# A change to a kernel

A Trainium2 kernel in Tile. Each change is traced through the code before it is run; then its result is given, and at the end why.

## The inputs

From the reference program:

~~~python
D_MODEL = 1024
BATCH = 1
SEQ = 1024
DEPTH = 1
CHUNK = 64
Q_BLOCK = 128
FOX_HEADS = 8
FOX_HEAD_DIM = 64
FOX_WIDTH = FOX_HEADS * FOX_HEAD_DIM
DIFF_HEADS = 4
DIFF_HEAD_DIM = 64
DIFF_V_DIM = 2 * DIFF_HEAD_DIM
DIFF_WIDTH = DIFF_HEADS * DIFF_V_DIM
N_BRANCH = 2
IN_COLS = 3 * FOX_WIDTH + FOX_HEADS + 3 * DIFF_WIDTH + N_BRANCH * D_MODEL
N_GROUPS = 4
EXPERTS_PER_GROUP = 8
N_EXPERTS = N_GROUPS * EXPERTS_PER_GROUP
TOP_K_EXPERT = 2
D_EXPERT = D_MODEL // 2
MOE_BLOCK = 128
EPS = 1e-6
kernel_name = "fox_diffattn_hiermoe_hybrid_block"
_drawn_inputs = setup_inputs
def setup_inputs(seed: int = 0) -> dict:
    key = jax.random.key(seed)
    ks = jax.random.split(key, 24)
    n = jax.random.normal
    f = jnp.float32
    L = DEPTH
    return {
        "x": n(ks[0], (BATCH, SEQ, D_MODEL), f),
        "g_mix": 1.0 + 0.01 * n(ks[1], (L, D_MODEL), f),
        "w_in": n(ks[2], (L, D_MODEL, IN_COLS), f) * D_MODEL ** -0.5,
        "b_fgate": 1.0 + 0.5 * n(ks[3], (L, FOX_HEADS), f),
        "b_gate": 0.1 * n(ks[4], (L, N_BRANCH * D_MODEL), f),
        "lam_q1": 0.1 * n(ks[5], (L, DIFF_HEAD_DIM), f),
        "lam_k1": 0.1 * n(ks[6], (L, DIFF_HEAD_DIM), f),
        "lam_q2": 0.1 * n(ks[7], (L, DIFF_HEAD_DIM), f),
        "lam_k2": 0.1 * n(ks[8], (L, DIFF_HEAD_DIM), f),
        "g_subln": 1.0 + 0.01 * n(ks[9], (L, DIFF_V_DIM), f),
        "w_pa": n(ks[10], (L, FOX_WIDTH, D_MODEL), f) * FOX_WIDTH ** -0.5,
        "w_pb": n(ks[11], (L, DIFF_WIDTH, D_MODEL), f) * DIFF_WIDTH ** -0.5,
        "w_o": n(ks[12], (L, D_MODEL, D_MODEL), f) * D_MODEL ** -0.5,
        "g_moe": 1.0 + 0.01 * n(ks[13], (L, D_MODEL), f),
        "w_group": n(ks[14], (L, D_MODEL, N_GROUPS), f) * D_MODEL ** -0.5,
        "b_group": 0.01 * n(ks[15], (L, N_GROUPS), f),
        "w_expert": n(ks[16], (L, D_MODEL, N_EXPERTS), f) * D_MODEL ** -0.5,
        "b_expert": 0.01 * n(ks[17], (L, N_GROUPS, EXPERTS_PER_GROUP), f),
        "w1": n(ks[18], (L, N_EXPERTS, D_MODEL, D_EXPERT), f) * D_MODEL ** -0.5,
        "w3": n(ks[19], (L, N_EXPERTS, D_MODEL, D_EXPERT), f) * D_MODEL ** -0.5,
        "w2": n(ks[20], (L, N_EXPERTS, D_EXPERT, D_MODEL), f) * D_EXPERT ** -0.5,
        "g_final": 1.0 + 0.01 * n(ks[21], (D_MODEL,), f),
    }
def setup_inputs(seed=0):
    import zlib
    import numpy as np
    out = dict(_drawn_inputs(seed))
    spreads = {}
    factors = {'g_mix': 2.918,
     'lam_q1': 8.0,
     'g_subln': 4.982,
     'g_moe': 2.984,
     'b_group': 8.0,
     'b_expert': 5.699,
     'g_final': 5.491}
    for name, (base, spread) in spreads.items():
        noise = np.random.default_rng([zlib.crc32(name.encode()), seed]).standard_normal(out[name].shape)
        drawn = base * np.exp(spread * noise) if base else spread * noise
        out[name] = __import__('jax').numpy.asarray(drawn.astype(out[name].dtype))
    for name, factor in factors.items():
        out[name] = (out[name] * factor).astype(out[name].dtype)
    return out
~~~

## The kernel

This version passes the check below. Parts that the changes do not touch are left out, as marked.

~~~python
import math
from contextlib import ExitStack
import concourse.bass as bass
import concourse.tile as tile
from concourse import mybir
from concourse._compat import with_exitstack
F32 = mybir.dt.float32
F32R = mybir.dt.float32r
BF16 = mybir.dt.bfloat16
I32 = mybir.dt.int32
AF = mybir.ActivationFunctionType
OP = mybir.AluOpType
AX = mybir.AxisListType
PSUM = bass.MemoryType.PSUM
S = 1024
D = 1024
NT = S // 128
KC = D // 128
FOX_H = 8
DIFF_H = 4
N_EXP = 32
# ... lines 22 to 29 left out
CAP = 96
# ... lines 31 to 35 left out
def split(nc, hi, lo, src, scale=None):
# ... lines 37 to 39 left out
    else:
        nc.scalar.activation(hi, src, AF.Copy, scale=scale)
        nc.vector.scalar_tensor_tensor(lo, src, scale, f32(hi), op0=OP.mult, op1=OP.subtract)
class Block:
    def __init__(self, ctx, tc, a):
        self.ctx, self.tc, self.nc, self.a = ctx, tc, tc.nc, a
    def pool(self, st, name, bufs=1, **kw):
        return st.enter_context(self.tc.tile_pool(name=name, bufs=bufs, reuse_waits="tile", **kw))
# ... lines 48 to 63 left out
    def constants_late(self):
# ... lines 65 to 69 left out
        nc.vector.tensor_scalar(self.cmask, jp, 0.0, NEG, op0=OP.is_gt, op1=OP.mult)
        self.before = c.tile([128, 128], BF16, name="before")
        nc.vector.tensor_scalar(self.before, jp, 0.0, None, op0=OP.is_gt)
# ... lines 73 to 81 left out
        nc.vector.tensor_scalar(self.bgate, self.bgate, 0.5, None, op0=OP.mult)
        nc.vector.tensor_scalar(self.gsub, self.gsub, 1.0 - LAM_INIT, None, op0=OP.mult)
        self.nlam = c.tile([128, 1], F32, name="nlam")
        with ExitStack() as st:
# ... lines 86 to 90 left out
            for i in range(2):
                nc.vector.scalar_tensor_tensor(lt[:, 2 * i], lt[:, 2 * i], 1.0, lt[:, 2 * i + 1],
                                               op0=OP.mult, op1=OP.mult, accum_out=ls[:, i:i + 1])
# ... lines 94 to 100 left out
    def rstd(self, pool, ss, n, tag, q=128):
        nc = self.nc
        m = pool.tile([q, 1], F32, name=tag + "m")
        nc.vector.tensor_scalar(m, ss, 1.0 / n, EPS, op0=OP.mult, op1=OP.add)
# ... lines 105 to 107 left out
    def stage_z1(self):
        nc, a = self.nc, self.a
        self.vscr_f = self.dram("vscr_f", [S, FOX_H, 128], F32)
        self.vscr_d = self.dram("vscr_d", [S, DIFF_H, 256], F32)
        self.ffall = self.cst.tile([128, NT, FOX_H], F32, name="ffall")
        with ExitStack() as st:
# ... lines 114 to 117 left out
            gm = gp.tile([128, D], F32, name="gm")
            W, X = {}, {}
            def load_x(t):
                X[t] = xp.tile([128, D], F32, name="xt", bufs=4)
                nc.sync.dma_start(X[t], a["x"][0, t * 128:(t + 1) * 128])
# ... lines 123 to 138 left out
            def norm(t):
                xt = X.pop(t)
                h = xp.tile([128, D], F32, name="h")
                ss = xp.tile([128, 1], F32, name="ss")
                nc.scalar.activation(h, xt, AF.Square, accum_out=ss)
                r = self.rstd(xp, ss, D, "r1")
                nc.vector.scalar_tensor_tensor(h, xt, r, gm, op0=OP.mult, op1=OP.mult)
# ... lines 146 to 191 left out
    def stage_forget(self, p, pp):
        nc = self.nc
        self.fscr = self.dram("fscr", [FOX_H, S], F32)
# ... lines 195 to 212 left out
        t1 = p.tile([8, S], F32, name="t1")
        for hb in range(2):
# ... lines 215 to 222 left out
            nc.vector.scalar_tensor_tensor(t1[:, c], ps[0:8], -1.0, t1[:, c], op0=OP.mult, op1=OP.subtract)
        nc.sync.dma_start(self.fscr, t1)
        yield
    def z2_setup(self, st):
        self.qscr_f = self.dram("qscr_f", [FOX_H, 128, S], F32)
        self.kscr_f = self.dram("kscr_f", [FOX_H, 128, S], F32)
        self.qscr_d = self.dram("qscr_d", [2 * DIFF_H, 128, S], F32)
        self.kscr_d = self.dram("kscr_d", [2 * DIFF_H, 128, S], F32)
        self.gscr = self.dram("gscr", [2 * D, S], F32)
        p = self.pool(st, "ht", side="right")
        self.hT = [p.tile([128, KC, S], F32R, name=f"ht{i}") for i in range(2)]
# ... lines 234 to 246 left out
    def z2_pieces(self, chunks):
        ahead = self.z2_weights(chunks[0][0])
        for i, c in enumerate(chunks):
            w = ahead
            for m in self.z2_chunk(*c, *w):
                yield
                if m == KC and i + 1 < len(chunks):
                    ahead = self.z2_weights(chunks[i + 1][0])
    def fill(self, n):
        self.owed += n
        while self.owed >= 1:
            self.owed -= 1
            next(self.pieces_z2, None)
    def z2_chunk(self, c0, kind, scr, j, hi, lo):
        nc = self.nc
        m = 0
        for hb in range(2):
# ... lines 264 to 276 left out
            else:
                sl = self.szp.tile([128, 512], F32, name="sl")
                split(nc, sh.bitcast(F32R), sl.bitcast(F32R), ps, 0.125 if kind == "q" else None)
                for i in range(2):
                    nc.sync.dma_start(scr[j + i, 0:64, tk], sh[64 * i:64 * i + 64])
                    nc.sync.dma_start(scr[j + i, 64:128, tk], sl[64 * i:64 * i + 64])
# ... lines 283 to 290 left out
    def att_setup(self, st):
        nc = self.nc
        self.oscr = [self.dram(f"oscr{s}", [D, S], F32) for s in range(2)]
# ... lines 294 to 304 left out
    def scores(self, Q, Qx, K, i, bias, mask):
# ... lines 306 to 308 left out
        t = self.tp.tile([128, S], F32, name="te")
        nm = None
        for c0 in range(0, n, 512):
# ... lines 312 to 320 left out
            nc.vector.tensor_tensor_reduce(out=t[:, c0:c0 + v], in0=ps[:, :v], in1=bias[:, c0:c0 + v], scale=-1.0,
                                           scalar=3.0e38 if nm is None else nm, op0=OP.add, op1=OP.min, accum_out=m)
# ... lines 323 to 340 left out
    def load_k(self, ks, h, hb):
        n = (hb + 1) * 512
        k = self.kp.tile([128, S], F32R, name="kk")
# ... lines 344 to 362 left out
    def pipeline(self, steps):
        prev = due = None
        self.late = []
        for fill, step in steps:
# ... lines 367 to 372 left out
            if prev:
                prev[0]()
# ... lines 375 to 377 left out
                due = prev[1]
            prev = scores
        prev[0]()
        for product in (due, prev[1]):
# ... lines 382 to 386 left out
    def fox_steps(self, h):
        nc = self.nc
        s = {}
        def step(i, fill):
            hb, n = i // 4, (i + 1) * 128
            if i == 0:
                s["K"] = self.load_k(self.kscr_f, h, 1)
                s["nF"] = self.bp.tile([128, S], F32, name="nF")
# ... lines 395 to 405 left out
            nc.vector.tensor_scalar(e[:, :n], e[:, :n], rs, None, op0=OP.mult)
# ... lines 407 to 410 left out
            def product():
                PT, V, q = s.pop(("PT", i - 1)), s["V"], slice(i % 4 * 128 - 128, i % 4 * 128 + 128)
# ... lines 413 to 423 left out
    def diff_bias(self):
        nc = self.nc
        self.bscr = self.dram("bscr", [DIFF_H, 128, S], F32)
        with ExitStack() as st:
            p = self.pool(st, "db")
            di = p.tile([128, S], I32, name="di")
            nc.gpsimd.iota(di, pattern=[[1, S]], base=-(S - 128), channel_multiplier=-1)
            dist = p.tile([128, S], F32, name="dist")
            nc.vector.tensor_copy(dist, di)
            nc.scalar.activation(dist, dist, AF.Abs)
            nc.vector.memset(dist[0:64, S - 64:], -NEG)
            b = p.tile([128, S], F32, name="db")
            for h in range(DIFF_H):
                nc.vector.tensor_scalar(b, dist, -(2.0 ** (-8.0 / DIFF_H * (h + 1))), None, op0=OP.mult)
                nc.sync.dma_start(self.bscr[h], b)
    def diff_steps(self, h):
        nc = self.nc
        s = {}
        def step(i, fill):
            hb, n = i // 4, (i + 1) * 128
            if i == 0:
                s["K"] = [self.load_k(self.kscr_d, 2 * h + c, 1) for c in range(2)]
                s["bias"] = self.bp.tile([128, S], F32, name="nF")
# ... lines 447 to 450 left out
            if i == 0:
                s["V"] = []
                for p in range(2):
# ... lines 454 to 456 left out
                    s["V"].append(v)
            po, rsum = s[hb]
            e1, r1 = self.scores(*s["Q"][0], s["K"][0], i, s["bias"][:, S - n:], False)
            fill(0.3)
            e2, r2 = self.scores(*s["Q"][1], s["K"][1], i, s["bias"][:, S - n:], False)
            cf = self.sp.tile([128, 1], F32, name="cf")
            nc.vector.reciprocal(cf, r2)
            nc.vector.scalar_tensor_tensor(cf, cf, self.nlam, r1, op0=OP.mult, op1=OP.mult)
            nc.vector.tensor_scalar(rsum[:, i % 4:i % 4 + 1], r1, r1, EPS, op0=OP.mult, op1=OP.mult)
            nc.vector.scalar_tensor_tensor(e1[:, :n], e2[:, :n], cf, e1[:, :n], op0=OP.mult, op1=OP.add)
# ... lines 467 to 470 left out
            def product():
                PT, V, q = s.pop(("PT", i - 1)), s["V"], slice(i % 4 * 128 - 128, i % 4 * 128 + 128)
# ... lines 473 to 480 left out
    def diff_norm(self, h, hb, po, rsum):
# ... lines 482 to 487 left out
        def factors():
# ... lines 489 to 491 left out
            ms = self.sp.tile([128, 4], F32, name="ms")
            nc.vector.scalar_tensor_tensor(ms, pr[:, 0:4], 1.0 / 128, rsum, op0=OP.mult, op1=OP.add)
            rc = self.sp.tile([128, 4], F32, name="rc")
            nc.gpsimd.tensor_tensor(rc, ms, self.mhalf[:, 0:4], op=OP.pow)
            rb.append(rc)
# ... lines 497 to 511 left out
    def proj_setup(self, sa, sb, sw):
        nc, a = self.nc, self.a
        self.x2 = self.dram("x2", [S, D], F32)
        self.h2 = self.dram("h2", [S, D], F32)
        self.ys = self.dram("ys", [2 * S, D], F32)
        self.rpsum = self.pool(sb, "ppt", 1, space=PSUM)
        self.ptb = self.rpsum.tile([CAP, 2 * N_EXP], F32, name="ptb")
# ... lines 519 to 524 left out
        self.gmoe = cp.tile([128, D], F32, name="gmoe")
        nc.sync.dma_start(self.gmoe, self.bcast(a["g_moe"]))
        wr = self.wroute = cp.tile([128, KC, N_GRP + N_EXP], F32, name="wr")
# ... lines 528 to 530 left out
        for nh in range(2):
            wop = self.pool((sb, sw)[nh], f"wo{nh}", 1, side="right")
            self.wo.append([wop.tile([128, KC, 512], F32R, name=f"wo{s}") for s in range(2)])
# ... lines 534 to 536 left out
        nc.vector.tensor_tensor(wr, wr, gcol.unsqueeze(2).to_broadcast([128, KC, N_GRP + N_EXP]), op=OP.mult)
        br = self.broute = cp.tile([128, N_GRP + N_EXP], F32, name="br")
# ... lines 539 to 564 left out
    def branches(self, hb):
# ... lines 566 to 572 left out
        Y = self.Y = [self.yp.tile([128, KC, 512], F32R, name=f"y{s}") for s in range(2)]
        for j in range(KC):
            hi, lo = self.bw.pop(j, None) or self.branch_weights(j)
            g = self.tpp.tile([128, 2, 512], F32, name="g")
            for b in range(2):
                nc.sync.dma_start(g[:, b], self.gscr[b * D + j * 128:b * D + (j + 1) * 128, tk])
            for b in range(2):
# ... lines 580 to 584 left out
                nc.vector.scalar_tensor_tensor(g[:, b], g[:, b], 1.0, ps, op0=OP.add, op1=OP.mult)
            nc.vector.tensor_add(g[:, 0], g[:, 0], g[:, 1])
            split(nc, Y[0][:, j], Y[1][:, j], g[:, 0], 0.5)
            if hb == 0:
                self.load_wo(j)
    def out_proj(self, t, nh, xt, before):
        nc, a = self.nc, self.a
        Y, wo = self.Y, self.wo[1 - nh]
# ... lines 593 to 595 left out
        for k in range(KC):
            if before and k in (3, 6):
                next(before, None)
            nc.tensor.matmul(ps, Y[0][:, k, q], wo[0][:, k], start=(k == 0), stop=False)
            nc.tensor.matmul(ps, Y[0][:, k, q], wo[1][:, k], start=False, stop=False)
            nc.tensor.matmul(ps, Y[1][:, k, q], wo[0][:, k], start=False, stop=(k == KC - 1))
        nc.vector.tensor_add(xt[:, n], ps, xt[:, n])
    def tile_norm(self, t, xt):
# ... lines 604 to 611 left out
        yield
        h = self.xpp.tile([128, D], F32, name="h2t")
        ss = self.xpp.tile([128, 1], F32, name="ss2")
        nc.vector.tensor_tensor_reduce(out=h, in0=xt, in1=xt, scale=1.0, scalar=0.0, op0=OP.mult, op1=OP.add, accum_out=ss)
        r = self.rstd(self.xpp, ss, D, "r2")
        pl = self.rpsum.tile([128, N_GRP + N_EXP], F32, name="pl")
        for k in range(KC):
            nc.tensor.matmul(pl, hT[:, k], self.wroute[:, k], start=(k == 0), stop=(k == KC - 1))
        lg = self.xpp.tile([128, N_GRP + N_EXP], F32, name="lg")
        nc.vector.scalar_tensor_tensor(lg, pl, r, self.broute, op0=OP.mult, op1=OP.add)
        nc.sync.dma_start(self.x2[rows], xt)
        with self.tc.issue_after(self.pow.ins):
            nc.gpsimd.tensor_tensor(h.rearrange("q (k p) -> q p k", k=KC), xt.rearrange("q (p k) -> q p k", k=KC),
                                    self.gmoe.rearrange("q (p k) -> q p k", k=KC), op=OP.mult)
        nc.scalar.activation(h, h, AF.Copy, scale=r)
        nc.sync.dma_start(self.h2[rows], h)
        if t < NT // 2:
            for i in range(4):
                self.ys_clear(4 * t + i)
        routed = self.route_tile(t, lg)
        yield
        self.place_tile(t, *routed)
    def route_setup(self):
        nc = self.nc
        p = self.rp = self.pool(self.ctx, "route")
        self.tbl_o = self.dram("tbl_o", [CAP * N_OVF, 2], F32)
        fill = p.tile([CAP, 2 * N_OVF], F32, name="fill")
        nc.vector.memset(fill, 0.0)
        nc.sync.dma_start(self.tbl_o.rearrange("(s e) c -> s (e c)", e=N_OVF), fill)
        self.io32 = p.tile([128, 32], F32, name="io32")
        nc.gpsimd.iota(self.io32, pattern=[[1, 32]], base=0, channel_multiplier=0, allow_small_or_imprecise_dtypes=True)
        self.rev32 = p.tile([128, 32], F32, name="rev32")
        nc.vector.tensor_scalar(self.rev32, self.io32, -1.0, 1000.0, op0=OP.mult, op1=OP.add)
        self.tok2 = p.tile([128, NT, 2], F32, name="tok2")
        nc.gpsimd.iota(self.tok2, pattern=[[128, NT], [S, 2]], base=0, channel_multiplier=1,
                       allow_small_or_imprecise_dtypes=True)
        self.yroom = p.tile([128, D], F32, name="ylast")
        self.ylast = self.yroom[:CAP]
        nc.gpsimd.memset(self.yroom, 0.0)
        self.pos = p.tile([128, NT, 2], F32, name="pos")
        self.eid = p.tile([128, NT, 2], F32, name="eid")
        self.rec = p.tile([128, NT, 2, 2], F32, name="rec")
        self.prev = p.tile([128, NT + 1, 32], BF16, name="prev")
        nc.vector.memset(self.prev[:, 0], 0.0)
        nc.vector.tensor_scalar(self.tok2, self.tok2, -PAD_ID, None, op0=OP.add)
        self.scattered = []
    def first_of(self, p, x, mx, n, tag):
        nc = self.nc
        c = p.tile([128, 32], F32, name=tag + "c")
        nc.vector.scalar_tensor_tensor(c[:, :n], x, mx, self.rev32[:, :n], op0=OP.is_equal, op1=OP.mult)
        mi = p.tile([128, 1], F32, name=tag + "i")
        nc.vector.reduce_max(mi, c[:, :n], axis=AX.X)
        return c[:, :n], mi
    def route_tile(self, t, lg):
        nc, p = self.nc, self.rwork
        gl, el = lg[:, 0:4], lg[:, 4:36]
        gm = p.tile([128, 1], F32, name="gm")
        nc.vector.reduce_max(gm, gl, axis=AX.X)
        gc, gi = self.first_of(p, gl, gm, 4, "g")
        pen = p.tile([128, 4], F32, name="pen")
        nc.vector.tensor_scalar(pen, gc, gi, NEG, op0=OP.not_equal, op1=OP.mult)
        em = p.tile([128, 4, 8], F32, name="em")
        nc.vector.tensor_tensor(em, el.rearrange("p (g e) -> p g e", g=4),
                                pen.unsqueeze(2).to_broadcast([128, 4, 8]), op=OP.add)
        x = em.rearrange("p g e -> p (g e)")
        v, oh, ix = [], [], []
        for k in range(2):
            mx = p.tile([128, 1], F32, name=f"v{k}")
            nc.vector.reduce_max(mx, x, axis=AX.X)
            c, mi = self.first_of(p, x, mx, 32, f"e{k}")
            o = p.tile([128, 32], F32, name=f"oh{k}")
            nc.vector.tensor_scalar(o, c, mi, None, op0=OP.is_equal)
            v.append(mx)
            oh.append(o)
            ix.append(mi)
            if k == 0:
                x2 = p.tile([128, 32], F32, name="em2")
                nc.vector.scalar_tensor_tensor(x2, o, NEG, x, op0=OP.mult, op1=OP.add)
# ... lines 690 to 701 stand in the diff
        gs = p.tile([128, 1], F32, name="gs")
        nc.scalar.activation(ge, gl, AF.Exp, bias=ngm, accum_out=gs)
        nv = p.tile([128, 1], F32, name="nv")
        nc.vector.tensor_scalar(nv, v[0], -1.0, None, op0=OP.mult)
        e2 = p.tile([128, 1], F32, name="e2")
        nc.scalar.activation(e2, v[1], AF.Exp, bias=nv)
        den = p.tile([128, 1], F32, name="den")
# ... lines 709 to 720 stand in the diff
        pp = self.rpsum.tile([128, 32], F32, name="pp")
        nc.tensor.matmul(pp, self.onesb, self.prev[:, t], start=True, stop=False)
        nc.tensor.matmul(pp, self.before, sel, start=False, stop=True)
        for k in range(2):
            j = p.tile([128, 32], F32, name="junk")
            nc.vector.scalar_tensor_tensor(j, pp, 1.0, oh[k], op0=OP.mult, op1=OP.mult,
                                           accum_out=self.pos[:, t, k:k + 1])
        for k in range(2):
            os = p.tile([128, CAP], F32, name="os")
            nc.vector.tensor_scalar(os, self.jcol[:, :CAP], self.pos[:, t, k:k + 1], None, op0=OP.is_equal)
            nc.tensor.matmul(self.ptb, os, rv[k].rearrange("p e c -> p (e c)"), start=(t == 0 and k == 0),
                             stop=(t == NT - 1 and k == 1))
    def tiles(self, order, after=None):
        steps, fresh, X = iter(()), False, {}
        firsts = [o for o in order if o[1] == 0]
        for t, nh in order:
            if nh == 0:
                X[t] = self.x2p.tile([128, D], F32, name="x2t") if t < NT // 2 else self.fx[t]
                self.nc.sync.dma_start(X[t], self.a["x"][0, t * 128:(t + 1) * 128])
            self.out_proj(t, nh, X[t], steps if fresh else None)
            fresh = False
            if after and (t, nh) == firsts[-1]:
                after()
            if nh == 1:
                for _ in steps:
                    pass
                steps, fresh = self.tile_norm(t, X[t]), True
        for _ in steps:
            pass
    def scatter_rows(self, tbl, idx, t, n):
        for k in range(2):
            d = self.nc.gpsimd.indirect_dma_start(
                out=tbl, out_offset=bass.IndirectOffsetOnAxis(ap=idx[:, k:k + 1], axis=0),
                in_=self.rec[:, t, k], in_offset=None, bounds_check=n - 1, oob_is_err=False)
            for o in self.scattered:
                self.tc.declare_no_dep(d.ins, o.ins, reason="no two tokens share a slot")
            self.scattered.append(d)
    def slots(self):
        nc, p = self.nc, self.rp
        tb = self.ptb.rearrange("s (e c) -> s e c", c=2)
        fi = self.rwork.tile([CAP, N_EXP], F32, name="sf")
        nc.vector.tensor_scalar(fi, tb[:, :, 0], float(S) - PAD_ID, -float(S), op0=OP.is_ge, op1=OP.mult)
        self.gi = p.tile([CAP, N_EXP], I32, name="sg")
        nc.vector.scalar_tensor_tensor(self.gi, tb[:, :, 0], PAD_ID, fi, op0=OP.add, op1=OP.add)
        self.yi = p.tile([CAP, N_EXP], I32, name="sy")
        nc.vector.tensor_scalar(self.yi, tb[:, :, 0], PAD_ID, None, op0=OP.add)
        self.wt = p.tile([CAP, N_EXP], F32, name="sw")
        self.slots_done = nc.vector.tensor_copy(self.wt, tb[:, :, 1])
    def overflow_slots(self, p, pp):
        nc = self.nc
        ps = pp.tile([128, 32], F32, name="mpt")
        nc.tensor.matmul(ps, self.onesb, self.prev[:, NT], start=True, stop=True)
        M = (S - 1) // CAP
        thr = p.tile([128, M], F32, name="othr")
        nc.gpsimd.iota(thr, pattern=[[CAP, M]], base=CAP, channel_multiplier=0, allow_small_or_imprecise_dtypes=True)
        bno = p.tile([1, N_OVF], F32, name="obno")
        nc.gpsimd.iota(bno, pattern=[[1, N_OVF]], base=0, channel_multiplier=0, allow_small_or_imprecise_dtypes=True)
        cnt = p.tile([128, 32], F32, name="cnt")
        nc.vector.tensor_copy(cnt, ps)
        wk = self.yroom[:, :672]
        gt = wk[:, :32 * M].rearrange("p (e m) -> p e m", m=M)
        nc.vector.tensor_tensor(gt, cnt.unsqueeze(2).to_broadcast([128, 32, M]),
                                thr.unsqueeze(1).to_broadcast([128, 32, M]), op=OP.is_gt)
        sums = []
        for i in range(2):
            sums.append(p.tile([128, 48], F32, name=f"osum{i}"))
            nc.gpsimd.memset(sums[i][:, :16], 0.0)
        nb = p.tile([128, 32], F32, name="nb")
        nc.vector.reduce_sum(nb, gt, axis=AX.X)
        nc.vector.tensor_copy(sums[0][:, 16:], nb)
        for i, d in enumerate((1, 2, 4, 8, 16)):
            a, b = sums[i % 2], sums[1 - i % 2]
            nc.vector.tensor_add(b[:, 16:], a[:, 16:], a[:, 16 - d:48 - d])
        inc = sums[1][:, 16:]
        ob = p.tile([128, 32], F32, name="ob")
        nc.vector.tensor_sub(ob, inc, nb)
        bl = p.tile([1, N_OVF + 1], F32, name="bl")
        le = wk[0:1].rearrange("p (b e) -> p b e", e=32)
        nc.vector.tensor_tensor(le, inc[0:1].unsqueeze(1).to_broadcast([1, N_OVF, 32]),
                                bno.unsqueeze(2).to_broadcast([1, N_OVF, 32]), op=OP.is_le)
        nc.vector.reduce_sum(bl[:, :N_OVF], le, axis=AX.X)
        nc.vector.tensor_scalar(bl[:, :N_OVF], bl[:, :N_OVF], float(N_EXP - 1), None, op0=OP.min)
# ... lines 803 to 805 left out
        pos, eid = [x.rearrange("p t k -> p (t k)") for x in (self.pos, self.eid)]
        oh = wk[:, :512].rearrange("p (t e) -> p t e", e=32)
        nc.vector.tensor_tensor(oh, self.io32.unsqueeze(1).to_broadcast([128, 2 * NT, 32]),
                                eid.unsqueeze(2).to_broadcast([128, 2 * NT, 32]), op=OP.is_equal)
        nc.vector.tensor_tensor(oh, oh, ob.unsqueeze(1).to_broadcast([128, 2 * NT, 32]), op=OP.mult)
        oo = p.tile([128, 2 * NT], F32, name="oo_")
        nc.vector.reduce_sum(oo, oh, axis=AX.X)
        po = p.tile([128, 2 * NT], F32, name="po_")
        nc.vector.tensor_scalar(po, pos, -float(CAP), float(N_OVF), op0=OP.add, op1=OP.mult)
# ... lines 815 to 818 left out
        nc.vector.reduce_sum(gs, ge, axis=AX.X)
        nc.vector.scalar_tensor_tensor(po, gs, 1.0 - float(CAP * N_OVF), po, op0=OP.mult, op1=OP.add)
        nc.vector.tensor_add(oo, oo, po)
        big = p.tile([128, 2 * NT], F32, name="big")
        nc.vector.tensor_scalar(big, pos, float(CAP), 1.0e6, op0=OP.is_lt, op1=OP.mult)
# ... lines 824 to 831 left out
    def slot(self, keep=False):
        p, i = self.free.pop(0)
        if not keep:
            self.free.append((p, i))
        return p.tile([128, 2 * D], F32, name=f"mraw{i}")
    def add_slots(self, st, n):
        p = self.pool(st, "mwr")
        self.free = [(p, i) for i in range(n)] + self.free
    def expert_piece(self, e, i):
        wi, s = divmod(i, 2)
        shape = [128, 4, D_EXP] if wi < 2 else [128, 2, D]
        raw = self.slot().rearrange("p (k n) -> p k n", k=shape[1])
        src = self.a[("w1", "w3", "w2")[wi]][0, ORDER[e] if isinstance(e, int) else e].rearrange("(p c) n -> p c n", p=128)
        d = self.nc.sync.dma_start(raw, src[:, s * shape[1]:(s + 1) * shape[1]])
        if len(self.loads) >= 3:
            self.tc.add_manual_dep(d.ins, self.loads[-3].ins.name, mybir.DependencyInfo(
                mybir.DependencyClass.Sync, mybir.DependencyReason.DATA), reason="few loads in flight")
        self.loads.append(d)
        return raw, shape
    def expert_split(self, raw, shape):
        nc = self.nc
        out = []
        for c in range(2):
            h = shape[1] // 2
            src = raw[:, c * h:(c + 1) * h]
            hi = self.wh.tile([128, D], F32R, name="mhi").rearrange("p (k n) -> p k n", k=h)
            lo = self.wh.tile([128, D], F32R, name="mlo").rearrange("p (k n) -> p k n", k=h)
            split(nc, hi, lo, src)
            out += [(hi[:, j], lo[:, j]) for j in range(h)]
        return out
    def expert_gather(self, X, gi):
        self.nc.gpsimd.indirect_dma_start(out=X, out_offset=None, in_=self.h2,
                                          in_offset=bass.IndirectOffsetOnAxis(ap=gi, axis=0),
                                          bounds_check=S - 1, oob_is_err=False)
    def expert_x(self, X):
        nc = self.nc
        XT = [self.xp.tile([128, KC, CAP], F32R, name=f"XT{s}") for s in range(2)]
        for k in range(0, KC, 4):
            pt = self.pt.tile([128, 4, CAP], F32, name="mpt")
            for j in range(4):
                nc.tensor.transpose(pt[:, j], X[:, (k + j) * 128:(k + j + 1) * 128], self.ident[:CAP, :CAP])
            split(nc, XT[0][:, k:k + 4], XT[1][:, k:k + 4], pt)
        return XT
    def expert_up(self, XT, w, m=0, mid=None):
        nc = self.nc
        ps = self.pab.tile([CAP, D_EXP], F32, name=f"m{m}", bufs=2 - m)
        for k in range(KC):
            if mid and k == 6:
                mid()
            hi, lo = w[k // 4][k % 4]
            nc.tensor.matmul(ps, XT[0][:, k], hi, start=(k == 0), stop=False)
            nc.tensor.matmul(ps, XT[0][:, k], lo, start=False, stop=False)
            nc.tensor.matmul(ps, XT[1][:, k], hi, start=False, stop=(k == KC - 1))
        return ps
    def expert_gated(self, a, b):
        nc = self.nc
        g = self.xp.tile([CAP, D_EXP], F32, name="mg", bufs=1)
        gp = g.rearrange("c (k p) -> c p k", k=4)
        nc.scalar.activation(gp, a.rearrange("c (p k) -> c p k", k=4), AF.Silu)
        self.last_mul = nc.vector.tensor_mul(gp, b.rearrange("c (p k) -> c p k", k=4), gp)
        return g
    def expert_g(self, g):
        nc = self.nc
        GT = [self.xp.tile([128, 4, CAP], F32R, name=f"GT{s}", bufs=1) for s in range(2)]
        pt = self.pt.tile([128, 4, CAP], F32, name="mpt")
        for j in range(4):
            nc.tensor.transpose(pt[:, j], g[:, j * 128:(j + 1) * 128], self.ident[:CAP, :CAP])
        split(nc, GT[0], GT[1], pt)
        return GT
    def expert_down(self, GT, w, wt, xs=None):
        nc = self.nc
        y = None if xs is not None else self.xp.tile([CAP, D], F32, name="my", bufs=1)
        ps = [self.py.tile([CAP, 512], F32, name="mpy") for _ in range(2)]
        for k in range(4):
            hi, lo = w[k // 2][k % 2]
            for n in range(2):
                nn = slice(n * 512, (n + 1) * 512)
                nc.tensor.matmul(ps[n], GT[0][:, k], hi[:, nn], start=(k == 0), stop=False)
                nc.tensor.matmul(ps[n], GT[0][:, k], lo[:, nn], start=False, stop=False)
                nc.tensor.matmul(ps[n], GT[1][:, k], hi[:, nn], start=False, stop=(k == 3))
        for n in range(2):
            nn = slice(n * 512, (n + 1) * 512)
            if xs is not None:
                nc.vector.scalar_tensor_tensor(xs[:, nn], ps[n], wt, xs[:, nn], op0=OP.mult, op1=OP.add)
            else:
                nc.scalar.activation(y[:, nn], ps[n], AF.Copy, scale=wt)
        self.down_ps = ps
        return y
    def scatter_y(self, y, yi):
        self.nc.gpsimd.indirect_dma_start(out=self.ys, out_offset=bass.IndirectOffsetOnAxis(ap=yi, axis=0),
                                          in_=y, in_offset=None, bounds_check=2 * S - 1, oob_is_err=False)
    def moe_pools(self, st, deep):
        self.xp = self.pool(st, "mx", 2 if deep else 1)
        self.wh = self.pool(st, "mwh", 8 if deep else 12)
        self.pt = self.pool(st, "mpt", 3, space=PSUM)
# ... lines 927 to 939 stand in the diff
        nc, a = self.nc, self.a
        XB = 2
        p = self.pool(st, "moe")
        X = [p.tile([CAP, D], F32, name=f"X{i}") for i in range(XB)]
        for i in range(XB):
            nc.gpsimd.memset(X[i], 0.0)
# ... lines 946 to 981 stand in the diff
                XT[e + 2] = self.expert_x(X[e % XB])
                if e + 3 < N_EXP:
                    self.expert_gather(X[(e + 1) % XB], gi[e + 3])
# ... lines 985 to 1000 stand in the diff
        nc.vector.scalar_tensor_tensor(sl[:, D:], sl[:, :D], r, self.gfin[:CAP], op0=OP.mult, op1=OP.mult)
        nc.gpsimd.indirect_dma_start(out=a["out"][0], out_offset=bass.IndirectOffsetOnAxis(ap=gi[-1], axis=0),
                                     in_=sl[:, D:], in_offset=None, bounds_check=S - 1, oob_is_err=False)
        for n in range(2):
            nc.scalar.activation(self.ylast[:, n * 512:(n + 1) * 512], self.down_ps[n], AF.Copy, scale=wt[-1])
        self.yilast = self.rp.tile([CAP, 1], I32, name="yilast")
        nc.vector.tensor_copy(self.yilast, yi[-1])
    def overflow(self):
        nc, tc = self.nc, self.tc
        n = nc.values_load(self.blk[0:1, N_OVF:N_OVF + 1], min_val=0, max_val=N_OVF)
        with tc.If(n > 0):
            self.scatter_y(self.ylast, self.yilast)
            self.overflow_scatter(self.oslots)
            with tc.For_i(0, n) as i, ExitStack() as st:
                self.free, self.loads = [], []
                self.add_slots(st, 6)
                self.moe_pools(st, False)
                X = self.xp.tile([CAP, D], F32, name="oX")
                nc.gpsimd.memset(X, 0.0)
                rec = self.xp.tile([CAP, 2], F32, name="orec")
                nc.sync.dma_start(rec, self.tbl_o.rearrange("(s e) c -> s e c", e=N_OVF)[:, bass.ds(i, 1)].rearrange("s e c -> s (e c)"))
                gy = self.xp.tile([CAP, 2], I32, name="ogy")
                fi = self.xp.tile([CAP, 1], F32, name="ofi")
                nc.vector.tensor_scalar(rec[:, 0:1], rec[:, 0:1], PAD_ID, None, op0=OP.add)
                nc.vector.tensor_scalar(fi, rec[:, 0:1], float(S), -float(S), op0=OP.is_ge, op1=OP.mult)
                nc.vector.tensor_add(gy[:, 0:1], rec[:, 0:1], fi)
                nc.vector.tensor_copy(gy[:, 1:2], rec[:, 0:1])
                self.expert_gather(X, gy[:, 0:1])
                e = nc.values_load(self.blk[0:1, bass.ds(i, 1)], engines=[mybir.EngineType.SP],
                                   min_val=0, max_val=N_EXP - 1)
                w = [self.expert_split(*self.expert_piece(e, j)) for j in range(6)]
                XT = self.expert_x(X)
                g = self.expert_gated(self.expert_up(XT, w[0:2]), self.expert_up(XT, w[2:4], 1))
                self.scatter_y(self.expert_down(self.expert_g(g), w[4:6], rec[:, 1:2]), gy[:, 1:2])
            with ExitStack() as st:
                p = self.pool(st, "ofin", 1)
                y = lambda: p.tile([128, 2 * D], F32, name="ofy", bufs=12)
# ... lines 1038 to 1045 stand in the diff
    def final_rows(self, tile, X):
        nc = self.nc
        self.gfin = tile()[:, :D]
        nc.sync.dma_start(self.gfin, self.bcast(self.a["g_final"]))
        ts = [t for t in range(NT) if t not in X]
        for t in ts[::2]:
            x = tile()
            for i in range(2):
# ... lines 1054 to 1068 stand in the diff
        nc.scalar.activation(junk, x, AF.Square, accum_out=ss)
        r = self.rstd(self.fp, ss, D, f"rf{t % 2}")
        nc.vector.scalar_tensor_tensor(y, x, r, self.gfin, op0=OP.mult, op1=OP.mult)
        self.nc.sync.dma_start(self.a["out"][0, t * 128:(t + 1) * 128], y)
    def run(self):
        self.constants()
        with ExitStack() as st:
            self.z2_setup(st)
            self.stage_z1()
            self.constants_late()
            self.route_setup()
            self.diff_bias()
            with self.tc.manual_schedule(engines={mybir.EngineType.PE}):
                with ExitStack() as sh:
                    self.att_setup(sh)
                    self.z2_all()
                    share = lambda steps, n: [(f * n / sum(g for g, _ in steps), s) for f, s in steps]
                    fox = [s for h in range(FOX_H) for s in self.fox_steps(h)]
                    diff = [s for h in range(DIFF_H) for s in self.diff_steps(h)]
                    self.pipeline(share(fox, 14 * 2 * KC) + share(diff, 12.5 * 2 * KC))
                sa = ExitStack()
                self.proj_first(sa)
                self.fill(2 * 2 * KC)
        with ExitStack() as sm:
            with ExitStack() as sb:
                sw = sb.enter_context(ExitStack())
                with sa:
                    self.proj_setup(sa, sb, sw)
                    self.branches(0)
                    self.tiles([(t, n) for t in range(4) for n in range(2)])
                    self.branches(1)
                fx = self.pool(sm, "fx4")
                self.fx = {t: fx.tile([128, D], F32, name=f"fx{t}") for t in range(NT // 2, NT)}
                self.moe_prefetch(sm)
                self.tiles([(t, n) for t in range(4, 8) for n in range(2)],
                           lambda: (sw.close(), self.more_pieces(sm, 3)))
                self.slots()
            with self.tc.manual_schedule(engines={mybir.EngineType.PE}):
                self.stage_moe(sm)
        self.overflow()
@with_exitstack
def hybrid_block_kernel(ctx: ExitStack, tc: tile.TileContext, **a):
    Block(ctx, tc, a).run()
_INS = ['x', 'g_mix', 'w_in', 'b_fgate', 'b_gate', 'lam_q1', 'lam_k1', 'lam_q2', 'lam_k2', 'g_subln',
        'w_pa', 'w_pb', 'w_o', 'g_moe', 'w_group', 'b_group', 'w_expert', 'b_expert', 'w1', 'w3', 'w2', 'g_final']
def kernel(**inputs):
    import numpy as _np
    import concourse.bacc as _bacc
    import concourse.tile as _tile
    from concourse import mybir as _mybir
    from concourse.bass_utils import run_bass_kernel_spmd as _run
    nc = _bacc.Bacc("TRN2", target_bir_lowering=False, num_devices=1)
    arrays, args = {}, {}
    for name in _INS:
        v = _np.ascontiguousarray(inputs[name])
        arrays[f"in_{name}_dram"] = v
        args[name] = nc.dram_tensor(f"in_{name}_dram", v.shape, _mybir.dt.from_np(v.dtype), kind="ExternalInput").ap()
    args["out"] = nc.dram_tensor("out_dram", (1, S, D), F32, kind="ExternalOutput").ap()
    with _tile.TileContext(nc) as tc:
        hybrid_block_kernel(tc, **args)
    r = _run(nc, [arrays], core_ids=[0])
    return r.results[0]["out_dram"]
~~~

## The check

Each version is built for the chip and then run in the instruction-level simulator with its race detector on. The run must end, and the outputs must be finite and agree with the reference within bounds. A version can fail by a data race, a semaphore race, a deadlock, NaN or inf, wrong values, a read of memory that it has not written, or a refusal by the build. The simulator fills memory that was never written with NaN and refuses most reads of bytes that still belong to an earlier tile. Tile gives a tile its slot at its first write; tiles of one tag take their slots in the order in which the code first writes them, while other ready work may be reordered; a deadlock over slots is found when the kernel is built.

## Change 1, to the kernel above

~~~diff
--- before.py
+++ after.py
@@ -690,12 +690,6 @@
                 x = x2
         sel = p.tile([128, 32], BF16, name="sel")
         nc.vector.tensor_add(sel, oh[0], oh[1])
-        for k in range(2):
-            nc.vector.tensor_scalar(self.eid[:, t, k:k + 1], ix[k], -1.0, 1000.0, op0=OP.mult, op1=OP.add)
-        sw = p.tile([128, 1], F32, name="sw")
-        nc.vector.tensor_scalar(sw, ix[0], ix[1], float(S), op0=OP.is_lt, op1=OP.mult)
-        nc.vector.tensor_add(self.rec[:, t, 0, 0:1], self.tok2[:, t, 0:1], sw)
-        nc.vector.tensor_sub(self.rec[:, t, 1, 0:1], self.tok2[:, t, 1:2], sw)
         ngm = p.tile([128, 1], F32, name="ngm")
         nc.vector.tensor_scalar(ngm, gm, -1.0, None, op0=OP.mult)
         ge = p.tile([128, 4], F32, name="ge")
@@ -709,12 +703,18 @@
         nc.vector.scalar_tensor_tensor(den, e2, 1.0, gs, op0=OP.add, op1=OP.mult)
         nc.vector.reciprocal(self.rec[:, t, 0, 1:2], den)
         nc.vector.tensor_mul(self.rec[:, t, 1, 1:2], self.rec[:, t, 0, 1:2], e2)
-        nc.vector.tensor_add(self.prev[:, t + 1], self.prev[:, t], sel)
+        sw = p.tile([128, 1], F32, name="sw")
+        nc.vector.tensor_scalar(sw, ix[0], ix[1], float(S), op0=OP.is_lt, op1=OP.mult)
+        nc.vector.tensor_add(self.rec[:, t, 0, 0:1], self.tok2[:, t, 0:1], sw)
+        nc.vector.tensor_sub(self.rec[:, t, 1, 0:1], self.tok2[:, t, 1:2], sw)
         rv = []
         for k in range(2):
             rv.append(p.tile([128, 32, 2], F32, name=f"rv{k}"))
             nc.vector.tensor_tensor(rv[k], oh[k].unsqueeze(2).to_broadcast([128, 32, 2]),
                                     self.rec[:, t, k].unsqueeze(1).to_broadcast([128, 32, 2]), op=OP.mult)
+        nc.vector.tensor_add(self.prev[:, t + 1], self.prev[:, t], sel)
+        for k in range(2):
+            nc.vector.tensor_scalar(self.eid[:, t, k:k + 1], ix[k], -1.0, 1000.0, op0=OP.mult, op1=OP.add)
         return oh, sel, rv
     def place_tile(self, t, oh, sel, rv):
         nc, p = self.nc, self.rwork
@@ -927,13 +927,17 @@
         self.pab = self.pool(st, "mpab", 2, space=PSUM)
         self.py = self.pool(st, "mpy", 2, space=PSUM)
     def moe_prefetch(self, st):
-        self.free, self.pieces, self.loads = [], {}, []
+        self.free, self.pieces, self.loads, self.nsplit = [], {}, [], 0
+        use = sorted(((e, m) for e in range(N_EXP) for m in range(3)), key=lambda x: 3 * x[0] + (-0.5, 1, 3)[x[1]])
+        self.order = [(e, 2 * m + i) for e, m in use for i in range(2)]
         self.more_pieces(st, 8)
     def more_pieces(self, st, n):
         self.add_slots(st, n)
-        i = len(self.loads)
-        for j in range(i, i + n):
-            self.pieces[divmod(j, 6)] = self.expert_piece(*divmod(j, 6))
+        self.load_ahead()
+    def load_ahead(self):
+        while self.order and len(self.loads) - self.nsplit < len(self.free):
+            x = self.order.pop(0)
+            self.pieces[x] = self.expert_piece(*x)
     def ys_clear(self, t):
         self.nc.sync.dma_start(self.ys[t * 128:(t + 1) * 128], self.yroom)
     def stage_moe(self, st):
@@ -946,36 +950,39 @@
         self.moe_pools(st, True)
         gi, yi, wt = [[x[:, o:o + 1] for o in ORDER] for x in (self.gi, self.yi, self.wt)]
         def weights(e, ms):
-            with self.tc.issue_after(self.slots_done.ins):
-                return [self.expert_split(*self.pieces.pop((e, 2 * m + i))) for m in ms for i in range(2)]
+            out = []
+            for m in ms:
+                for i in range(2):
+                    with self.tc.issue_after(self.slots_done.ins):
+                        out.append(self.expert_split(*self.pieces.pop((e, 2 * m + i))))
+                    self.nsplit += 1
+                    self.load_ahead()
+            return out
         for e in range(2):
             self.expert_gather(X[e], gi[e])
-        XT = {e: self.expert_x(X[e]) for e in range(2)}
+        XT = {0: self.expert_x(X[0])}
         self.expert_gather(X[0], gi[2])
         up0 = self.expert_up(XT[0], weights(0, [0]))
         for e in range(N_EXP):
             last = e == N_EXP - 1
-            if not last:
-                for i in range(6):
-                    if (e + 1, i) not in self.pieces:
-                        self.pieces[e + 1, i] = self.expert_piece(e + 1, i)
             if e == N_EXP - 4:
                 XS = self.final_rows(lambda: self.slot(True), self.fx)
-                Y = self.final_load(self.slot, 0)
-            if e == N_EXP - 3:
                 sl = self.slot(True)[:CAP]
+                self.final_add(XS, 0)
                 for half, src in ((0, self.x2), (1, self.ys)):
                     nc.gpsimd.indirect_dma_start(out=sl[:, half * D:(half + 1) * D], out_offset=None, in_=src,
                                                  in_offset=bass.IndirectOffsetOnAxis(ap=gi[-1], axis=0),
                                                  bounds_check=S - 1, oob_is_err=False)
-                nc.vector.tensor_add(sl[:, :D], sl[:, :D], sl[:, D:])
             if last:
-                Y = self.final_load(self.slot, 1)
+                self.final_add(XS, 1)
             g = self.expert_gated(up0, self.expert_up(XT.pop(e), weights(e, [1]), 1))
+            ahead = None if last else weights(e + 1, [0])
             w = weights(e, [2])
+            if e == 0:
+                XT[1] = self.expert_x(X[1])
             GT = []
             if not last:
-                up0 = self.expert_up(XT[e + 1], weights(e + 1, [0]), mid=lambda: GT.extend(self.expert_g(g)))
+                up0 = self.expert_up(XT[e + 1], ahead, mid=lambda: GT.extend(self.expert_g(g)))
             else:
                 GT = self.expert_g(g)
             if e + 2 < N_EXP:
@@ -985,16 +992,14 @@
             y = self.expert_down(GT, w, wt[e], sl if last else None)
             if not last:
                 self.scatter_y(y, yi[e])
-            if N_EXP - 4 <= e < N_EXP - 2:
-                for t in range(NT)[e % 2 * 4:e % 2 * 4 + 4]:
-                    nc.vector.tensor_add(XS[t], XS[t], Y[t])
+            if e == N_EXP - 2:
+                nc.vector.tensor_add(sl[:, :D], sl[:, :D], sl[:, D:])
             if e == 3:
                 self.oslots = self.overflow_slots(p, self.pt)
         self.fp = p
         junk = self.slot(True)
         for t in range(NT):
-            nc.vector.tensor_add(XS[t], XS[t], Y[t])
-            self.final_norm(t, XS[t], junk[:, t % 2 * D:(t % 2 + 1) * D], Y[t])
+            self.final_norm(t, XS[t], junk[:, t % 2 * D:(t % 2 + 1) * D], XS[t])
         ss = p.tile([CAP, 1], F32, name="ssl")
         nc.scalar.activation(sl[:, D:], sl[:, :D], AF.Square, accum_out=ss)
         r = self.rstd(p, ss, D, "rl", CAP)
@@ -1038,8 +1043,7 @@
                 X = self.final_rows(y, {})
                 self.fp = p
                 for k in range(2):
-                    for t, r in self.final_load(y, k).items():
-                        nc.vector.tensor_add(X[t], X[t], r)
+                    self.final_add(X, k)
                 for t in range(NT):
                     o = y()
                     self.final_norm(t, X[t], o[:, :D], o[:, D:])
@@ -1054,15 +1058,9 @@
                 X[t + i] = x[:, i * D:(i + 1) * D]
                 nc.sync.dma_start(X[t + i], self.x2[(t + i) * 128:(t + i + 1) * 128])
         return X
-    def final_load(self, tile, k):
-        Y = {}
-        for t in range(0, NT, 2):
-            y = tile()
-            self.nc.sync.dma_start(y.rearrange("p (t d) -> p t d", t=2),
-                                   self.ys[k * S + t * 128:k * S + (t + 2) * 128].rearrange("(t p) d -> p t d", p=128))
-            for i in range(2):
-                Y[t + i] = y[:, i * D:(i + 1) * D]
-        return Y
+    def final_add(self, X, k):
+        for t in range(NT):
+            self.nc.gpsimd.dma_start(X[t], self.ys[k * S + t * 128:k * S + (t + 1) * 128], accum_op=OP.add)
     def final_norm(self, t, x, junk, y):
         nc = self.nc
         ss = self.fp.tile([128, 1], F32, name=f"ssf{t % 2}")
~~~

### Trace

1. Hunks in order.
 - `route_tile`: the writes of `eid`, `sw`, `rec[..,0:1]` and `prev[:, t+1]` move later.
 - `moe_prefetch`/`more_pieces`: new `nsplit`, `order`, `load_ahead`; weight loads follow a sorted list over tags `mraw{i}`.
 - `stage_moe`: `weights` counts splits and loads ahead. `expert_x(X[1])` moves into e = 0, and `weights(e+1,[0])` precedes `weights(e,[2])`. `sl` is taken at e = 28 and its add happens after e = 30. `final_add` replaces `final_load` plus vector adds.
 - Tail: `final_norm` writes in place over `XS[t]`.
 - `overflow`: `final_add(X, k)` replaces loads into `ofy` tiles.
 - `final_load` becomes `final_add`, a GpSimd DMA with `accum_op=OP.add` from `ys` into `X[t]`.

2. Routing. Does `rv` read `rec[:, t, k]` before both columns exist? Column 1 is written by `reciprocal(self.rec[:, t, 0, 1:2], den)` and `tensor_mul(self.rec[:, t, 1, 1:2], ...)`. Column 0 is written by the moved `tensor_add`/`tensor_sub`. All four stand before `rv = []`. `prev[:, t+1]` is first read by the next tile's `place_tile` (or as `prev[:, NT]` at e = 3), and `eid` by `overflow_slots`. `ix`, `oh` and `sel` keep their readers inside the same tile's routing. This hunk only changes order.

3. Load order against split order. Keys are 3e-0.5, 3e+1, 3e+3, so `order` runs (0,m0), (0,m1), (1,m0), (0,m2), (1,m1), (2,m0), (1,m2) and so on. The splits run `weights(0,[0])`, then per e `weights(e,[1])`, `weights(e+1,[0])`, `weights(e,[2])`, which is the same sequence. At the end the keys 92.5, 93, 94, 96 give (31,m0), (30,m2), (31,m1), (31,m2), again the split order. Keys of `pieces` are (e, 2m+i) on both sides.

4. Ring of slots. `add_slots(st, 8)` gives 8 loads and returns `free` to old0..old7. `add_slots(st, 3)` puts three new slots in front; 8 - 0 < 11, so loads 8, 9 and 10 take them and `free` is old0..old7, new0..new2. The first split gives 11 - 1 < 11, and load 11 takes old0, which held piece 0, just split. In the middle, load n+11 takes piece n's slot after split n. Every pop finds its piece, since loads run ahead of splits.

5. e = 28, where slots are kept. Splits done: m0 for 0..28 gives 58 pieces, m1 for 0..27 gives 56, m2 for 0..27 gives 56; total 170. Loads are 181, so all 11 slots hold unsplit pieces. `final_rows` keeps three (gfin, rows 0-1, rows 2-3) and `sl` a fourth. These are the slots of pieces 170..173: (28,m1) twice and (29,m0) twice. Their new tiles are written in code before those pieces are split. Is this a cycle? The new DMAs wait for release after the splits. Those splits need the raw data, already loading, and `wh` space.

6. `wh` space: 8 buffers of each name, 4 per matrix, so two matrices. The (28,m1) split needs (28,m0) matmuls, emitted as `up0` in e = 27. The (29,m0) split needs (27,m2) matmuls, emitted in `expert_down` of e = 27. The (28,m2) split needs (28,m1) matmuls, emitted before `ahead`. None reads gfin, `XS` or `sl`. At e = 0, (1,m0) reuses (0,m0), whose matmuls stand before the loop. PE's fixed order therefore never reaches a matmul that waits on a later one.

7. Does the GpSimd chain close the cycle instead? `final_add(XS, 0)` on rows 0..3 waits for x2 loads, which wait for the splits of step 5. Scatter 28 waits for these reads of `ys`, and `my` (bufs=1) makes expert 29's output wait for scatter 28. The splits of step 5 need matmuls emitted by e = 27 at most (step 6), and the `XT` tiles behind those were produced by e = 27 from earlier gathers. Tile places work that is ready, so the stalled DMAs need not stand before it. All edges point from split to DMA to scatter. No cycle.

8. After the keep, `free` has 7 slots holding pieces 174..180. `load_ahead` sees 181 - nsplit < 7 first at nsplit = 175, and load 181 takes the slot of piece 174, just split. Eleven loads remain, 181..191, and all are issued before their pops. `junk` pops a ring slot after the loop, when every piece is split.

9. XT and X. With `XT = {0: ...}`, the gather of gi[2] into X[0] follows the transposes of X[0]. At e = 0, `XT[1] = self.expert_x(X[1])` precedes `expert_up(XT[e + 1], ahead, ...)` and also the gather of gi[3] into X[1]. XT has two buffers: XT[2] takes XT[0]'s, whose last reader is the m1 product before it. `mpt` has 3 buffers, of which `expert_x` uses two, each evacuated by its split. Closed.

10. Accumulating DMA: legality and order. The Trainium skill's DMA page says accumulate is SWDGE only, and `self.nc.gpsimd.dma_start` is SWDGE. Source and destination are both F32 [128,1024], so there is no cast. The page warns that a destination touched by another access during the accumulate loses writes. Rows 0..3 are written by the x2 DMA into the same tile, and rows 4..7 are the `fx` tiles that `out_proj` last wrote and `tile_norm` read. Tile orders each access to the tile, so each accumulate waits for the earlier writer, and the k = 1 pass waits for k = 0. No address is named twice within one DMA.

11. Values in `ys`. Does the k = 0 half hold everything at e = 28? The previous text read the same half at the same e with `final_load(self.slot, 0)`, and k = 1 at `last`, so the cut points have not moved; ORDER itself is left out. `sl` now gathers `ys` at e = 28 instead of 29. It reads rows up to S-1, the same half that `final_add(XS, 0)` takes as complete at that point. The passing code relied on that for all tokens, so those of the last expert are included. The sum is still (x2 + y0) + y1. Tokens of the last expert are overwritten by the indirect write from `sl`.

12. `sl` contents: lanes skipped by `bounds_check` keep old weight bytes, which are finite, and their output write is skipped too. The add at e = 30 precedes the read in `expert_down(..., sl if last else None)`.

13. In-place norm: `scalar_tensor_tensor(y, x, r, self.gfin)` with y equal to x overlaps exactly, element by element, and the Square has read `x` before it. `junk` halves alternate within one tile and are tracked.

14. Overflow: `ofy` has 12 buffers. Tiles are gfin, four x, then eight `o`: 13. Would tile 13 need gfin's buffer, which `final_norm(7)` still reads? Slots come from a free pool, not a fixed rotation, and `o` of t = 0 is freed after its output DMA. The earlier text drew 21 tiles with gfin held throughout, and its thirteenth was equally drawn before gfin was finished. Peak need drops here, so it closes.

15. Weighing. The riskiest new access is the accumulate into kept slots that still hold unsplit weights when the code reaches e = 28. It is closed by the splits at `ahead = None if last else weights(e + 1, [0])` and `weights(e, [1])`, which depend on nothing taken from those tiles. The remaining doubt is the unseen ORDER line and how the builder takes the accumulate. The forecast is that the version passes.

Verdict before the run: it passes the check (chance of passing: 83 in 100).

### Result

The version passed the check. It also gave the right result on a Trainium2 chip.

## Why change 1 passed

A near version read memory that it had not written, or went out of bounds:

~~~text
RuntimeError: Attempt to read data for sbuf tensor rec_1358 (id: 122) accessed memory that's potentially conflicting with
  - wraw_548 (line 125, id: 69)
~~~

From that version to this one:

~~~diff
--- before.py
+++ after.py
@@ -704,4 +704,8 @@
         nc.vector.reciprocal(self.rec[:, t, 0, 1:2], den)
         nc.vector.tensor_mul(self.rec[:, t, 1, 1:2], self.rec[:, t, 0, 1:2], e2)
+        sw = p.tile([128, 1], F32, name="sw")
+        nc.vector.tensor_scalar(sw, ix[0], ix[1], float(S), op0=OP.is_lt, op1=OP.mult)
+        nc.vector.tensor_add(self.rec[:, t, 0, 0:1], self.tok2[:, t, 0:1], sw)
+        nc.vector.tensor_sub(self.rec[:, t, 1, 0:1], self.tok2[:, t, 1:2], sw)
         rv = []
         for k in range(2):
@@ -712,8 +716,4 @@
         for k in range(2):
             nc.vector.tensor_scalar(self.eid[:, t, k:k + 1], ix[k], -1.0, 1000.0, op0=OP.mult, op1=OP.add)
-        sw = p.tile([128, 1], F32, name="sw")
-        nc.vector.tensor_scalar(sw, ix[0], ix[1], float(S), op0=OP.is_lt, op1=OP.mult)
-        nc.vector.tensor_add(self.rec[:, t, 0, 0:1], self.tok2[:, t, 0:1], sw)
-        nc.vector.tensor_sub(self.rec[:, t, 1, 0:1], self.tok2[:, t, 1:2], sw)
         return oh, sel, rv
     def place_tile(self, t, oh, sel, rv):
~~~

The easiest place to break is `route_tile`, where the record writes move relative to their reader. `tensor_tensor(rv[k], ...)` reads `self.rec[:, t, k]` whole: column 0 (the row in `ys`, less `PAD_ID`) and column 1 (weight). Here `tensor_add(self.rec[:, t, 0, 0:1], ...)` and `tensor_sub(self.rec[:, t, 1, 0:1], ...)` stand before `rv = []`, as do the two column 1 writes.

The near version puts those two column 0 writes after the multiply. Its message names `rec_1358` read over bytes of `wraw_548`. The reader is likely the `rv` multiply, because its column 0 operand is then unwritten; the message does not print the reading instruction. The rule, from the stated check, is that the simulator refuses most reads of bytes still belonging to an earlier tile. Tile can order a read after a write only if the code puts the write first.

The rest of the change also holds. `order` matches the split sequence, so each load that `weights` starts through `load_ahead` takes a slot whose piece was just split. Four slots kept at e = 28 wait for pieces 170 to 173, whose splits need nothing from the kept tiles. Accumulating DMAs go through `nc.gpsimd`, as the Trainium skill's DMA page requires, and Tile orders the two passes on each `X[t]`.

The trace in hindsight. The forecast was right. Step 2 decided the risk the near run exposes: "All four stand before `rv = []`". Step 2 also has one false statement: `prev[:, t+1]` "is first read by the next tile's `place_tile`". The next tile's `route_tile` reads it earlier, in `tensor_add(self.prev[:, t + 1], self.prev[:, t], sel)`; the write still precedes that read. Recounted and right: 170 splits and 181 loads at e = 28, 11 slots less 4, first reload at 175 splits, 13 overflow tiles against 21 before.

Step 11 rested on the left-out ORDER. Step 12 assumed skipped lanes keep usable bytes. The pass settles that the build accepts the accumulate and finds no slot cycle; the separate chip run gave the right result. Whether the overflow branch ran is not shown.

To carry over. When writes to columns of a shared record move, check that every column is written, in code order, before the first operand that reads the whole record.
